# Hybrid layer: gated linear attention, windowed attention, convolution, merge, layer norm

A Trainium2 kernel in Tile, and a series of changes to it. Each change is traced through the code, then its result is given.

Every projection except the last 512 columns of `w_out` runs through `gemm`, which loads 8 KiB-per-partition weight granules, splits each half into a rounded `hi` and a remainder `lo` on ScalarE and VectorE, and accumulates three products per k tile in two PSUM banks of `accp`. The recurrent branch `hgrn` and the attention branch `attn` are generators, and `pump()` advances the first queued one after each half granule, so their steps are placed between projection matmuls. `hgrn` builds a causal weight matrix `st` level by level, with h = 1 to 64 and `s01` for h = 128, from prefix and suffix log sums, and PSUM banks of the four-slot tag `bg` carry its products. The merge stage gates three branch projections, sums them into `ms`, and `w_out` with a residual and a layer norm gives the output. Tile orders all engines by tile accesses and by the slots of each tag, of which `w8` has twelve.

## The inputs

The reference program's inputs, by name, type and shape:

~~~text
x: float32 [1, 256, 2048]
w_in: float32 [1, 2048, 16896]
w_proj_hgrn: float32 [1, 1024, 2048]
w_proj_attn: float32 [1, 1024, 2048]
w_proj_conv: float32 [1, 1024, 2048]
w_out: float32 [1, 2048, 2048]
lb_param: float32 [1, 1024]
hgrn_norm_g: float32 [1, 1024]
attn_sinks: float32 [1, 16]
conv_w: float32 [1, 3, 1024]
rel_bias: float32 [32, 16]
ln_g: float32 [1, 2048]
ln_b: float32 [1, 2048]
~~~

## The kernel

This version passes the check below.

~~~python
import math
from contextlib import ExitStack
import numpy as np
import concourse.bass as bass
import concourse.tile as tile
from concourse import mybir
from concourse.masks import make_identity
F32 = mybir.dt.float32
F32R = mybir.dt.float32r
U8 = mybir.dt.uint8
AF = mybir.ActivationFunctionType
ALU = mybir.AluOpType
AX = mybir.AxisListType
P = 128
T = 256
D = 2048
KT = D // P
NC = 512
HW = 1024
HD = 128
AH = 16
DH = 64
KVH = 4
ALPHA = 2.0 ** 0.25
LN_EPS = 1e-5
RMS_EPS = 1e-6
NEG = -3.0e38
LEVELS = (4, 8, 16)
EYE, NEAR, FAR, MASKS = 0, {1: 128, 2: 192}, 320, 512
BIG = 2.0 ** 64
LN_BIG = 64.0 * math.log(2.0)
HALF = 1024
W2 = 8
WARM = 2
POOL = 512
AI, AG = 0, 2
AQ, AFG, BQ, BG, BK, BV = 0, 4, 8, 12, 16, 17
CB, CC, CX, CG = 18, 22, 26, 30
MA, MB, MC = 34, 42, 50
def hybrid_kernel(ctx, tc, a, out):
    nc = tc.nc
    PSUM = bass.MemoryType.PSUM
    const = ctx.enter_context(tc.tile_pool(name="const", bufs=1))
    rawp = ctx.enter_context(tc.tile_pool(name="rawp", bufs=3))
    hip = ctx.enter_context(tc.tile_pool(name="hip", bufs=4))
    lop = ctx.enter_context(tc.tile_pool(name="lop", bufs=4))
    w8 = ctx.enter_context(tc.tile_pool(name="w8", bufs=12))
    w4 = ctx.enter_context(tc.tile_pool(name="w4", bufs=7))
    sm = ctx.enter_context(tc.tile_pool(name="sm", bufs=4))
    drp = ctx.enter_context(tc.tile_pool(name="drp", bufs=1, space=bass.MemoryType.DRAM))
    accp = ctx.enter_context(tc.tile_pool(name="accp", bufs=4, space=PSUM))
    bgp = ctx.enter_context(tc.tile_pool(name="bgp", bufs=4, space=PSUM))
    def t8(shape, name, dt=F32):
        return w8.tile(shape, dt, tag="w8", name=name)
    def t4(shape, name, dt=F32):
        return w4.tile(shape, dt, tag="w4", name=name)
    def t2(shape, name, dt=F32):
        return w4.tile(shape, dt, tag="w2", name=name, bufs=W2)
    def bank(name):
        return bgp.tile([P, NC], F32, tag="bg", name=name)
    def f32(ap):
        return ap.bitcast(F32)
    xs = [t8([P, 4, 2, T], f"xs{i}", F32R) for i in range(4)]
    def split_to(dst, src):
        nc.scalar.copy(out=dst[:, :, 0], in_=src)
        nc.vector.tensor_sub(out=dst[:, :, 1], in0=src, in1=f32(dst[:, :, 0]))
    def load_x(k0, n):
        xr = t4([P, n, T], f"xr{k0}")
        nc.sync.dma_start(out=xr, in_=a["xT"][:, k0 : k0 + n])
        return xs[k0 // 4][:, k0 % 4 : k0 % 4 + n], xr
    tasks = []
    def pump(n=1):
        while n and tasks:
            try:
                next(tasks[0])
                n -= 1
            except StopIteration:
                tasks.pop(0)
    def load_granule(src):
        raw = rawp.tile([P, 2, HALF], F32, tag="raw", name="raw")
        nc.sync.dma_start(out=raw, in_=src.rearrange("p (s n) -> p s n", s=2))
        return raw
    def split_w(r, hi=None, lo=None):
        hi = hi if hi is not None else hip.tile([P, HALF], F32R, tag="hi", name="hi")
        lo = lo if lo is not None else lop.tile([P, HALF], F32R, tag="lo", name="lo")
        nc.scalar.copy(out=hi, in_=r)
        nc.vector.tensor_sub(out=lo, in0=r, in1=f32(hi))
        return hi, lo
    def first_granule(src, k0, pieces):
        raw = rawp.tile([P, 2 * HALF], F32, tag="raw", name="raw")
        loaded = []
        at = 0
        for n in pieces:
            x = load_x(k0 + at, n)
            c = slice(at * NC, (at + n) * NC)
            nc.sync.dma_start(out=raw[:, c], in_=src[:, c])
            loaded.append((x, c))
            at += n
        halves = []
        for x, c in loaded:
            split_to(*x)
            if c.start % HALF == 0:
                halves.append((hip.tile([P, HALF], F32R, tag="hi", name="hi"), lop.tile([P, HALF], F32R, tag="lo", name="lo")))
            w = slice(c.start % HALF, c.start % HALF + c.stop - c.start)
            split_w(raw[:, c], *[y[:, w] for y in halves[-1]])
        return halves
    def accumulators():
        return [accp.tile([P, NC], F32, tag="acc", name="acc") for _ in range(2)]
    def rows(acc, xk, hi, lo, ts, first, last):
        nc.tensor.matmul(out=acc, lhsT=xk[:, 0, ts], rhs=hi, start=first, stop=False)
        nc.tensor.matmul(out=acc, lhsT=xk[:, 1, ts], rhs=hi, start=False, stop=False)
        nc.tensor.matmul(out=acc, lhsT=xk[:, 0, ts], rhs=lo, start=False, stop=last)
    def columns(acc, xk, hi, lo, first, last):
        if not first:
            nc.tensor.matmul(out=acc[:, :T], lhsT=lo, rhs=xk[:, 0], start=False, stop=False)
        nc.tensor.matmul(out=acc, lhsT=hi, rhs=xk, start=first, stop=last)
        if first:
            nc.tensor.matmul(out=acc[:, :T], lhsT=lo, rhs=xk[:, 0], start=False, stop=False)
    def gemm(src, xs, n, major, first=None):
        acc = accumulators()
        per = HALF // n
        kt = src.shape[0] * 2 * per
        k = 0
        for g in range(src.shape[0]):
            if first:
                halves = first_granule(src[g], k, first[g])
            else:
                raw = load_granule(src[g])
            for s in range(2):
                hi, lo = halves[s] if first else split_w(raw[:, s])
                for j in range(per):
                    xk = xs[k // 4][:, k % 4]
                    for b in range(2):
                        c = slice(b * P, b * P + P)
                        if major == "rows":
                            w = slice(j * n, j * n + n)
                            rows(acc[b][:, :n], xk, hi[:, w], lo[:, w], c, k == 0, k == kt - 1)
                        else:
                            w = slice(j * n + b * P, j * n + b * P + P)
                            columns(acc[b], xk, hi[:, w], lo[:, w], k == 0, k == kt - 1)
                    k += 1
                pump()
        return acc
    def rows512(c, first=None):
        return gemm(a["w_rows"][c], xs, NC, "rows", first)
    def columns256(c):
        return gemm(a["w_cols"][c], xs, T, "columns")
    def total(out, acc, p=slice(0, P)):
        rest = sm.tile([P, T], F32, name="rest", bufs=3)
        nc.scalar.copy(out=rest[p], in_=acc[p, T:])
        nc.vector.tensor_add(out=out, in0=acc[p, :T], in1=rest[p])
    def swish(out, x, scale=1.0):
        nc.scalar.activation(out=out, in_=x, func=AF.Sigmoid)
        nc.vector.scalar_tensor_tensor(out=out, in0=x, scalar=scale, in1=out, op0=ALU.mult, op1=ALU.mult)
    def constants():
        c = {}
        c["ident"] = const.tile([P, P], F32, name="ident")
        make_identity(nc, c["ident"])
        one = t2([P, P], "one")
        nc.vector.memset(one, 1.0)
        c["ones"] = const.tile([P, P], F32R, name="ones")
        nc.vector.tensor_copy(out=c["ones"], in_=one)
        c["mhalf"] = const.tile([P, 8], F32, name="mhalf")
        nc.vector.memset(c["mhalf"], -0.5)
        c["lnw"] = const.tile([P, 1], F32, name="lneps")
        nc.vector.memset(c["lnw"], LN_EPS)
        c["mask"] = const.tile([P, MASKS], U8, name="mask")
        mask = t4([P, MASKS], "maskf")
        nc.sync.dma_start(out=mask, in_=a["mask"])
        nc.vector.tensor_copy(out=c["mask"], in_=mask)
        c["gn"] = const.tile([P, HW], F32, name="gn")
        nc.sync.dma_start(out=c["gn"], in_=a["hgrn_norm_g"].partition_broadcast(P))
        c["cw"] = const.tile([P, 8, 3], F32, name="cw")
        nc.sync.dma_start(out=c["cw"], in_=a["conv_w"])
        c["sink"] = const.tile([P, AH], F32, name="sink")
        nc.sync.dma_start(out=c["sink"], in_=a["attn_sinks"].partition_broadcast(P))
        c["nsink"] = const.tile([P, AH], F32, name="nsink")
        nc.vector.tensor_scalar_mul(c["nsink"], c["sink"], -1.0)
        lbp = sm.tile([P, 8], F32, name="lbp")
        nc.sync.dma_start(out=lbp, in_=a["lb_param"])
        e = sm.tile([P, 8], F32, name="lbe")
        nc.vector.tensor_sub(out=e, in0=lbp, in1=lbp)
        nc.scalar.activation(out=e, in_=e, func=AF.Exp)
        r = sm.tile([P, 8], F32, name="lbr")
        nc.vector.reciprocal(out=r, in_=e)
        nc.vector.tensor_mul(out=e, in0=e, in1=r)
        c["lb"] = const.tile([P, 8], F32, name="lb")
        nc.vector.tensor_sub(out=c["lb"], in0=e, in1=e)
        c["oml"] = const.tile([P, 8], F32, name="oml")
        nc.vector.tensor_scalar(out=c["oml"], in0=c["lb"], scalar1=-1.0, scalar2=1.0,
                                op0=ALU.mult, op1=ALU.add)
        return c
    def load_bias(c):
        rb = sm.tile([32, AH], F32, name="rb")
        nc.gpsimd.dma_start(out=rb, in_=a["rel_bias"])
        oh = t4([32, 384], "oh")
        nc.gpsimd.dma_start(out=oh, in_=a["onehot"])
        neg = t4([AH, 384], "neg")
        nc.gpsimd.dma_start(out=neg, in_=a["negmask"].partition_broadcast(AH))
        ps = bank("bias_ps")
        nc.tensor.matmul(out=ps[:AH, :384], lhsT=rb, rhs=oh, start=True, stop=True)
        nc.vector.tensor_add(out=neg, in0=ps[:AH, :384], in1=neg)
        dr = drp.tile([AH, 384], F32, name="bias_dr")
        nc.gpsimd.dma_start(out=dr, in_=neg)
        c["bias"] = dr
    def transpose_pairs(srcs, name):
        for i in range(0, len(srcs), 2):
            ps = bank(name)
            for j in range(2):
                for t in range(2):
                    o = (2 * j + t) * P
                    nc.tensor.transpose(out=ps[:, o : o + P], in_=srcs[i + j][t], identity=C["ident"])
            yield i, ps.rearrange("p (j t) -> p j t", j=2)
    def rows_out(acc, name, silu=False):
        y = t4([P, 2, NC], name)
        for t in range(2):
            if silu:
                swish(y[:, t], acc[t])
            else:
                nc.scalar.copy(out=y[:, t], in_=acc[t])
        return y
    def forget(hf, u, f, acc):
        for b in range(2):
            total(f[:, b], acc[b])
        nc.scalar.activation(out=f, in_=f, func=AF.Sigmoid)
        for b in range(2):
            h = 4 * hf + 2 * u + b
            nc.vector.tensor_scalar(out=f[:, b], in0=f[:, b], scalar1=C["oml"][:, h : h + 1],
                                    scalar2=C["lb"][:, h : h + 1], op0=ALU.mult, op1=ALU.add)
    def hgrn(hf, fk, q, v, gate):
        f, k = fk[:, 0], fk[:, 1]
        nc.vector.tensor_scalar(out=k, in0=f, scalar1=-1.0, scalar2=1.0, op0=ALU.mult, op1=ALU.add)
        yield
        ps_ = t8([P, 2, 4, T], "PS")
        pre, suf = ps_[:, 0], ps_[:, 1]
        big = t4([P, 4, T], "big")
        nc.vector.tensor_scalar(out=big, in0=f, scalar1=2.0**-32, scalar2=BIG, op0=ALU.is_lt, op1=ALU.mult)
        nc.vector.scalar_tensor_tensor(out=pre, in0=big, scalar=1.0, in1=f, op0=ALU.max, op1=ALU.mult)
        nc.scalar.activation(out=pre, in_=pre, func=AF.Ln)
        yield
        nc.vector.scalar_tensor_tensor(out=pre, in0=big, scalar=-LN_BIG / BIG, in1=pre, op0=ALU.mult, op1=ALU.add)
        nc.gpsimd.memset(suf, 0.0)
        yield
        st = t8([P, 4, 2, P], "st")
        nc.gpsimd.memset(st, 0.0)
        kp = t8([P, 2, 4, T], "kp")
        nc.gpsimd.memset(kp, 0.0)
        def near(e, dst, mask):
            hi, lo = t2([P, 512], "nh", F32R), t2([P, 512], "nl", F32R)
            nc.scalar.copy(out=hi, in_=e)
            nc.vector.tensor_sub(out=lo, in0=e, in1=f32(hi))
            yield
            ps = bank("near")
            nc.tensor.matmul(out=ps, lhsT=C["ones"], rhs=hi, start=True, stop=False)
            nc.tensor.matmul(out=ps, lhsT=C["ones"], rhs=lo, start=False, stop=True)
            r = mask.shape[-1]
            nc.vector.copy_predicated(out=dst, mask=mask, data=ps.rearrange("p (x b r) -> p x b r", x=dst.shape[1], r=r))
        for i in range(2):
            e = t2([P, 2, T], "e")
            nc.vector.tensor_mul(out=e, in0=q[:, 2 * i : 2 * i + 2], in1=k[:, 2 * i : 2 * i + 2])
            yield from near(e.rearrange("p h t -> p (h t)"), st[:, 2 * i : 2 * i + 2].rearrange("p h t (o r) -> p (h t) o r", o=1),
                 C["mask"][:, EYE : EYE + P].rearrange("p (a o r) -> p a o r", a=1, o=1).to_broadcast([P, 4, 1, P]))
            yield
        s01 = None
        for n, h in enumerate((1, 2, 4, 8, 16, 32, 64, 128)):
            nb = T // (2 * h)
            def halves(x, h=h):
                y = x.rearrange("p h t -> p (h t)").rearrange("p (b two r) -> p b two r", two=2, r=h)
                return y[:, :, 0], y[:, :, 1]
            qlo, qup = halves(q)
            klo, kup = halves(k)
            plo, pup = halves(pre)
            slo, sup = halves(suf)
            flo, fup = halves(f)
            qc = t2([P, 4, P], "qc")
            qv = qc.rearrange("p h t -> p (h t)").rearrange("p (b r) -> p b r", r=h)
            kk = kp[:, n % 2]
            if h == 1:
                nc.vector.tensor_mul(out=qv, in0=qup, in1=fup)
                kv = klo
            else:
                eu = t2([P, 512], "eu")
                el = t2([P, 512], "el")
                euv = eu.rearrange("p (b r) -> p b r", r=h)
                elv = el.rearrange("p (b r) -> p b r", r=h)
                nc.scalar.activation(out=euv, in_=pup, func=AF.Exp)
                nc.scalar.activation(out=elv, in_=slo, func=AF.Exp)
                nc.vector.tensor_mul(out=qv, in0=qup, in1=euv)
                kv = elv if h == 2 else halves(kk)[0]
                nc.vector.tensor_mul(out=kv, in0=klo, in1=elv)
            if h < 128:
                nc.vector.tensor_add(out=slo, in0=slo, in1=pup[:, :, h - 1 : h].to_broadcast([P, 4 * nb, h]))
                nc.vector.tensor_add(out=pup, in0=pup, in1=plo[:, :, h - 1 : h].to_broadcast([P, 4 * nb, h]))
            yield
            if h < 128:
                b = 64 // h
                dst = st.rearrange("p h t (b two r) -> p (h t) b two r", two=2, r=h)[:, :, :, 1]
            if h <= 2:
                for j in range(h):
                    e = t2([P, 512], "e")
                    nc.vector.tensor_mul(out=e.rearrange("p (b r) -> p b r", r=h), in0=qv,
                                         in1=kv[:, :, j : j + 1].to_broadcast([P, 4 * nb, h]))
                    yield from near(e, dst, C["mask"][:, NEAR[h] + 64 * j : NEAR[h] + 64 * j + 64]
                         .rearrange("p (a b r) -> p a b r", a=1, r=h).to_broadcast([P, 8, b, h]))
                    yield
                continue
            ps = bank("lev")
            if 32 <= h < 128:
                for hd in range(4):
                    for t in range(2):
                        for i in range(b):
                            s_ = slice(2 * h * i, 2 * h * i + h)
                            o = (2 * hd + t) * h
                            nc.tensor.matmul(out=ps[s_, o : o + h],
                                             lhsT=kk[:, hd, t * P + s_.start : t * P + s_.stop],
                                             rhs=qc[:, hd, t * 64 + i * h : t * 64 + i * h + h], start=True, stop=True)
                for i in range(b):
                    s_ = slice(2 * h * i, 2 * h * i + h)
                    nc.scalar.copy(out=dst[s_, :, i], in_=ps[s_, : 8 * h].rearrange("p (x r) -> p x r", x=8))
            elif h < 128:
                for hd in range(4):
                    for t in range(2):
                        o = (2 * hd + t) * 16
                        for i in range(4):
                            nc.tensor.matmul(out=ps[32 * i : 32 * i + 32, o : o + 16],
                                             lhsT=kk[:, hd, t * P + 32 * i : t * P + 32 * i + 32],
                                             rhs=qc[:, hd, t * 64 + 16 * i : t * 64 + 16 * i + 16],
                                             start=True, stop=True)
                for i in range(4):
                    r_ = slice(32 * i, 32 * i + 32)
                    m = (C["mask"][r_, FAR + 64 * (n - 2) + 16 * i : FAR + 64 * (n - 2) + 16 * i + 16]
                         .rearrange("p (a b r) -> p a b r", a=1, r=h).to_broadcast([32, 8, 16 // h, h]))
                    nc.vector.copy_predicated(out=dst[r_, :, 16 // h * i : 16 // h * (i + 1)], mask=m,
                                              data=ps[r_, : 8 * 16].rearrange("p (x b r) -> p x b r", x=8, r=h))
            else:
                for hd in range(4):
                    nc.tensor.matmul(out=ps[:, hd * P : hd * P + P], lhsT=kk[:, hd, 0:P], rhs=qc[:, hd],
                                     start=True, stop=True)
                s01 = t2([P, 4, P], "s01")
                nc.scalar.copy(out=s01, in_=ps.rearrange("p (h t) -> p h t", h=4))
            yield
        ss = sm.tile([P, 8], F32, name="ss")
        pvs = []
        for t in range(2):
            ps = bank("pv")
            for hd in range(4):
                c = slice(hd * P, hd * P + P)
                if t:
                    nc.tensor.matmul(out=ps[:, c], lhsT=s01[:, hd], rhs=v[:, 0, c], start=True, stop=False)
                nc.tensor.matmul(out=ps[:, c], lhsT=st[:, hd, t], rhs=v[:, t, c], start=(t == 0), stop=True)
            for hd in range(4):
                sq = sm.tile([P, P], F32, name="sq", bufs=1)
                nc.scalar.activation(out=sq, in_=ps[:, hd * P : hd * P + P], func=AF.Square,
                                     accum_out=ss[:, 4 * t + hd : 4 * t + hd + 1])
            pvs.append(ps)
            yield
        nc.vector.tensor_scalar(out=ss, in0=ss, scalar1=1.0 / HD, scalar2=RMS_EPS, op0=ALU.mult, op1=ALU.add)
        rs = sm.tile([P, 8], F32, name="rs")
        nc.gpsimd.tensor_tensor(out=rs, in0=ss, in1=C["mhalf"], op=ALU.pow)
        o = t4([P, 2, NC], "oa")
        for t in range(2):
            for hd in range(4):
                c = slice(hd * P, hd * P + P)
                nc.vector.scalar_tensor_tensor(out=o[:, t, c], in0=pvs[t][:, c], scalar=rs[:, 4 * t + hd : 4 * t + hd + 1],
                                               in1=gate[:, t, c], op0=ALU.mult, op1=ALU.mult)
        yield
        outs["a"].append(t8([P, 4, 2, T], "oa", F32R))
        for i, ps in transpose_pairs([[o[:, t, h * P : h * P + P] for t in range(2)] for h in range(4)], "oaT"):
            split_to(outs["a"][hf][:, i : i + 2], ps)
            yield
    def attn(hf, q, kz, v, gate):
        bias = t8([P, 8, 256], "bias")
        dr = C["bias"]
        nc.gpsimd.dma_start(
            out=bias, in_=bass.AP(dr.tensor, dr.offset + hf * 8 * 384, [[1, P], [384, 8], [1, 256]]))
        bias = bias.rearrange("p (two x) k -> p x two k", two=2)
        yield
        yield
        y = t4([P, 4, T], "yb")
        hh = slice(8 * hf, 8 * hf + 8)
        sink = C["sink"][:, hh].rearrange("p (two x) -> p x two", two=2)
        nsink = C["nsink"][:, hh].rearrange("p (two x) -> p x two", two=2)
        for blk in range(2):
            nk = 128 * (blk + 1)
            for g in range(2):
                xx = slice(2 * g, 2 * g + 2)
                s = t4([P, 2, 2, nk], "s")
                for x in range(2):
                    if x == 0 or blk:
                        ps = bank("sc")
                    o_ = (x * 2 * nk) % NC
                    for i, (m, n) in enumerate(((0, 0), (1, 0), (0, 1))):
                        nc.tensor.matmul(out=ps[:, o_ : o_ + 2 * nk], lhsT=q[:, 2 * g + x, m, blk * P : blk * P + P],
                                         rhs=kz[n][:, hf, :, 0:nk], start=(i == 0), stop=(i == 2))
                    if blk:
                        nc.vector.scalar_tensor_tensor(
                            out=s[:, x], in0=ps.rearrange("p (two k) -> p two k", two=2), scalar=DH**-0.5,
                            in1=bias[:, 2 * g + x, :, nk - 1 :: -1], op0=ALU.mult, op1=ALU.add)
                if not blk:
                    for x in range(2):
                        nc.vector.scalar_tensor_tensor(
                            out=s[:, x], in0=ps[:, x * 256 : x * 256 + 256].rearrange("p (two k) -> p two k", two=2),
                            scalar=DH**-0.5, in1=bias[:, 2 * g + x, :, nk - 1 :: -1], op0=ALU.mult, op1=ALU.add)
                nm = sm.tile([P, 2, 2], F32, name="nm")
                nc.vector.tensor_reduce(out=nm, in_=s, op=ALU.max, axis=AX.X, negate=True)
                nc.vector.tensor_tensor(out=nm, in0=nm, in1=nsink[:, xx], op=ALU.min)
                es = sm.tile([P, 2, 2], F32, name="es")
                nc.vector.tensor_add(out=es, in0=nm, in1=sink[:, xx])
                den = sm.tile([P, 2, 2], F32, name="den")
                nc.scalar.activation(out=es, in_=es, func=AF.Exp)
                for x in range(2):
                    for w in range(2):
                        nc.scalar.activation(out=s[:, x, w], in_=s[:, x, w], func=AF.Exp, bias=nm[:, x, w : w + 1],
                                             accum_out=den[:, x, w : w + 1])
                nc.vector.tensor_add(out=den, in0=den, in1=es)
                nc.vector.reciprocal(out=den, in_=den)
                nc.vector.tensor_mul(out=s, in0=s, in1=den.rearrange("p x (w o) -> p x w o", o=1)
                                     .to_broadcast([P, 2, 2, nk]))
                yield
                yield
                yield
                pT = [t4([P, blk + 1, NC], "pT", F32R) for _ in range(2)]
                for j in range(blk + 1):
                    ps = bank("pT")
                    for x in range(4):
                        nc.tensor.transpose(out=ps[:, x * P : x * P + P], in_=s[:, x // 2, x % 2, j * P : j * P + P],
                                            identity=C["ident"])
                    nc.scalar.copy(out=pT[0][:, j], in_=ps)
                    nc.vector.tensor_sub(out=pT[1][:, j], in0=ps, in1=f32(pT[0][:, j]))
                yield
                yield
                ps = bank("pvb")
                c = slice(hf * P, hf * P + P)
                for j in range(blk + 1):
                    for i, (m, n) in enumerate(((0, 0), (1, 0), (0, 1))):
                        nc.tensor.matmul(out=ps, lhsT=v[m][:, j, c], rhs=pT[n][:, j],
                                         start=(j == 0 and i == 0), stop=(j == blk and i == 2))
                for w in range(2):
                    r = slice(64 * w, 64 * w + 64)
                    q_ = slice(blk * P, blk * P + P)
                    nc.vector.tensor_mul(out=y[r, xx, q_], in0=ps[r].rearrange("p (x two q) -> p x two q", x=2, two=2)[:, :, w],
                                         in1=gate[r, xx, q_])
                yield
        outs["b"].append(t8([P, 4, 2, T], "ob", F32R))
        split_to(outs["b"][hf], y)
    def conv(u):
        acc = columns256(CC + u)
        h = t2([P, 2, T], "hc")
        for b in range(2):
            total(h[:, b], acc[b])
        acc = columns256(CX + u)
        y = t2([P, 2, T], "yc")
        for b in range(2):
            total(y[:, b], acc[b])
        hp = t4([P, 2, T + 2], "hp")
        nc.vector.memset(hp[:, :, 0:2], 0.0)
        nc.vector.tensor_mul(out=hp[:, :, 2:], in0=h, in1=y)
        for b in range(2):
            w = C["cw"][:, 2 * u + b]
            nc.scalar.mul(out=y[:, b], in_=hp[:, b, 0:T], mul=w[:, 0:1])
            for j in (1, 2):
                nc.vector.scalar_tensor_tensor(out=y[:, b], in0=hp[:, b, j : j + T], scalar=w[:, j : j + 1],
                                               in1=y[:, b], op0=ALU.mult, op1=ALU.add)
        acc = columns256(CG + u)
        for b in range(2):
            total(h[:, b], acc[b])
        g = t2([P, 2, T], "gc")
        swish(g, h)
        nc.vector.tensor_mul(out=y, in0=y, in1=g)
        acc = columns256(CB + u)
        for b in range(2):
            total(h[:, b], acc[b])
        nc.vector.tensor_mul(out=y, in0=y, in1=h)
        if u % 2 == 0:
            outs["c"].append(t8([P, 4, 2, T], "oc", F32R))
        split_to(outs["c"][-1][:, 2 * (u % 2) : 2 * (u % 2) + 2], y)
    C = {}
    outs = {"a": [], "b": [], "c": []}
    warm = t2([P, NC], "warm")
    nc.vector.memset(warm, 0.0)
    ps = bank("warm")
    for _ in range(WARM):
        nc.tensor.matmul(out=ps, lhsT=warm[:, :P], rhs=warm, start=True, stop=True)
    first = ((1, 1, 2), (2, 2), (2, 2), (2, 2))
    for hf in range(2):
        v = rows_out(rows512(AI + hf, None if hf else first), "va")
        q = t4([P, 4, T], "qa")
        for u in range(2):
            acc = columns256(AQ + 2 * hf + u)
            qr = t2([P, 2, T], "qr")
            for b in range(2):
                total(qr[:, b], acc[b])
            swish(q[:, 2 * u : 2 * u + 2], qr, HD**-0.5)
        if hf == 0:
            C.update(constants())
        fk = t8([P, 2, 4, T], "fk")
        for u in range(2):
            forget(hf, u, fk[:, 0, 2 * u : 2 * u + 2], columns256(AFG + 2 * hf + u))
        gate = rows_out(rows512(AG + hf), "ga", silu=True)
        nc.gpsimd.tensor_mul(out=gate, in0=gate,
                             in1=C["gn"][:, hf * NC : hf * NC + NC].rearrange("p (o n) -> p o n", o=1)
                             .to_broadcast([P, 2, NC]))
        tasks.append(hgrn(hf, fk, q, v, gate))
    conv(0)
    load_bias(C)
    acc = gemm(a["w_cols"][BV], xs, T, "rows")
    vb = t4([P, 2, 2, KVH * DH], "vb", F32R)
    vb = [vb[:, i] for i in range(2)]
    for t in range(2):
        nc.scalar.copy(out=vb[0][:, t], in_=acc[t][:, 0:T])
        nc.vector.tensor_sub(out=vb[1][:, t], in0=acc[t][:, 0:T], in1=f32(vb[0][:, t]))
    acc = columns256(BK)
    kr = t2([P, 2, T], "kr")
    kz = [t8([P, 2, 2, T], f"kz{i}", F32R) for i in range(2)]
    for b in range(2):
        nc.gpsimd.memset(f32(kz[b]), 0.0)
        total(kr[:, b], acc[b])
    for w in range(2):
        r = slice(64 * w, 64 * w + 64)
        nc.scalar.copy(out=kz[0][r, :, w], in_=kr[r])
        nc.vector.tensor_sub(out=kz[1][r, :, w], in0=kr[r], in1=f32(kz[0][r, :, w]))
    for hf in range(2):
        gate = t4([P, 4, T], "gb")
        for u in range(2):
            acc = columns256(BG + 2 * hf + u)
            gr = t2([P, 2, T], "gr")
            for b in range(2):
                total(gr[:, b], acc[b])
            swish(gate[:, 2 * u : 2 * u + 2], gr)
        q = t8([P, 4, 2, T], "qb", F32R)
        for u in range(2):
            acc = columns256(BQ + 2 * hf + u)
            qr = t2([P, 2, T], "qr")
            for b in range(2):
                total(qr[:, b], acc[b])
            split_to(q[:, 2 * u : 2 * u + 2], qr)
        tasks.append(attn(hf, q, kz, vb, gate))
    for u in range(1, 4):
        conv(u)
    pump(100)
    ms = []
    branches = ((MA, "w_proj_hgrn", "a"), (MB, "w_proj_attn", "b"), (MC, "w_proj_conv", "c"))
    for d in range(8):
        m = t2([P, 2, T], "merged")
        for n, (mc, wp, br) in enumerate(branches):
            acc = columns256(mc + d)
            sg = t2([P, 2, T], "sg")
            for b in range(2):
                total(sg[:, b], acc[b])
            nc.scalar.activation(out=sg, in_=sg, func=AF.Sigmoid)
            acc = gemm(a[wp][d], outs[br], T, "columns")
            y = m if n == 0 else t2([P, 2, T], "y")
            for b in range(2):
                total(y[:, b], acc[b])
            nc.vector.tensor_mul(out=y, in0=y, in1=sg)
            if n:
                nc.vector.tensor_add(out=m, in0=m, in1=y)
        if d % 2 == 0:
            ms.append(t8([P, 4, 2, T], "m", F32R))
        split_to(ms[-1][:, 2 * (d % 2) : 2 * (d % 2) + 2], m)
    xr = [t8([P, D], f"xres{t}") for t in range(2)]
    z = xr
    for t in range(2):
        nc.scalar.dma_start(out=xr[t], in_=a["x"][t * P : t * P + P])
    lg, lb = t8([P, D], "lg"), t8([P, D], "lbt")
    nc.scalar.dma_start(out=lg, in_=a["ln_g"].partition_broadcast(P))
    nc.scalar.dma_start(out=lb, in_=a["ln_b"].partition_broadcast(P))
    stats = [sm.tile([P, 8, 6], F32, name=f"stats{t}", bufs=1) for t in range(2)]
    def residual(t, c, acc):
        nc.vector.scalar_tensor_tensor(out=z[t][:, c], in0=xr[t][:, c], scalar=ALPHA, in1=acc,
                                       op0=ALU.mult, op1=ALU.add)
        for at in range(c.start, c.stop, T):
            nc.vector.bn_stats(out=stats[t][:, at // T], in_=z[t][:, at : at + T])
    def layer_norm(t):
        mv = sm.tile([P, 2], F32, name="mv")
        nc.vector.bn_aggr(out=mv, in_=stats[t])
        neg = sm.tile([P, 1], F32, name="nmean")
        nc.vector.tensor_scalar_mul(neg, mv[:, 0:1], -1.0)
        rstd = sm.tile([P, 1], F32, name="rstd")
        nc.scalar.activation(out=rstd, in_=mv[:, 1:2], func=AF.Sqrt, bias=C["lnw"])
        nc.vector.reciprocal(out=rstd, in_=rstd)
        pools = [slice(0, POOL // 2), slice(POOL // 2, POOL)]
        for c in pools:
            nc.scalar.activation(out=z[t][:, c], in_=z[t][:, c], func=AF.Identity, bias=neg)
            nc.gpsimd.tensor_mul(out=z[t][:, c], in0=z[t][:, c], in1=lg[:, c])
        step = (D - POOL) // 3
        for c in pools[:1] + [slice(at, at + step) for at in range(POOL, D, step)] + pools[1:]:
            y = z[t][:, c]
            if c in pools:
                nc.scalar.mul(out=y, in_=y, mul=rstd)
                nc.gpsimd.tensor_add(out=y, in0=y, in1=lb[:, c])
            else:
                nc.vector.scalar_tensor_tensor(out=y, in0=y, scalar=mv[:, 0:1], in1=lg[:, c],
                                               op0=ALU.subtract, op1=ALU.mult)
                nc.vector.scalar_tensor_tensor(out=y, in0=y, scalar=rstd, in1=lb[:, c], op0=ALU.mult, op1=ALU.add)
            (nc.scalar if c in pools else nc.sync).dma_start(out=out[t * P : t * P + P, c], in_=y)
    for n in range(3):
        acc = gemm(a["w_out"][n], ms, NC, "rows")
        for t in range(2):
            residual(t, slice(n * NC, n * NC + NC), acc[t])
    parts = []
    for g in range(4):
        raw = load_granule(a["w_out"][3, g])
        for s in range(2):
            if g >= 2:
                parts.append(split_w(raw[:, s]))
            else:
                if s == 0:
                    h8, l8 = t8([P, 2, HALF], "h8", F32R), t8([P, 2, HALF], "l8", F32R)
                parts.append(split_w(raw[:, s], h8[:, s], l8[:, s]))
    for t, at, n in ((0, 0, NC), (1, 0, T), (1, T, T)):
        acc = accp.tile([P, NC], F32, tag="acc", name="acc")[:, :n]
        for k in range(KT):
            hi, lo = parts[k // 2]
            w = slice(k % 2 * NC + at, k % 2 * NC + at + n)
            rows(acc, ms[k // 4][:, k % 4], hi[:, w], lo[:, w], slice(t * P, t * P + P), k == 0, k == KT - 1)
        residual(t, slice(3 * NC + at, 3 * NC + at + n), acc)
        if at + n == NC:
            layer_norm(t)
def _weights(w, n):
    k, m = w.shape
    per = 2 * HALF // n
    return np.ascontiguousarray(
        w.reshape(k // (P * per), per, P, m // n, n).transpose(3, 0, 2, 1, 4)
    ).reshape(m // n, k // (P * per), P, 2 * HALF)
def _w_in(w):
    segment = lambda at, width: w[:, at : at + width]
    in_rows = [segment(2048, HW), segment(3072, HW)]
    in_cols = [segment(0, HW), segment(1024, HW), _paired(segment(4096, HW)), _paired(segment(5632, HW)),
               segment(5120, 256), segment(5376, 256), segment(6656, 4 * HW), segment(10752, 3 * D)]
    return (np.concatenate([_weights(x, NC) for x in in_rows]), np.concatenate([_weights(x, T) for x in in_cols]))
def _paired(w):
    k = w.shape[0]
    return w.reshape(k, 2, 2, 4, DH).transpose(0, 1, 3, 2, 4).reshape(k, HW)
def _shape_constants():
    n_buckets, max_distance = 32, 128
    dist = np.arange(128)
    exact = n_buckets // 2
    logd = (np.log(np.maximum(dist, 1).astype(np.float32) / np.float32(exact))
            / np.float32(math.log(max_distance / exact))).astype(np.float32)
    large = exact + (logd * np.float32(n_buckets - exact)).astype(np.int32)
    bucket = np.where(dist < exact, dist, np.minimum(large, n_buckets - 1))
    onehot = np.zeros((32, 384), np.float32)
    negmask = np.full((384,), NEG, np.float32)
    for r in range(128):
        onehot[bucket[r], 127 + r] = 1.0
        negmask[127 + r] = 0.0
    mask = np.zeros((P, MASKS), np.float32)
    mask[:, EYE : EYE + P] = np.eye(P)
    for c in range(64):
        for h in (1, 2):
            for j in range(h):
                mask[2 * h * (c // h) + j, NEAR[h] + 64 * j + c] = 1
        for n, h in enumerate(LEVELS):
            b = c // h
            mask[2 * h * b : 2 * h * b + h, FAR + 64 * n + c] = 1
    return onehot, negmask, mask
def kernel(**inputs):
    import concourse.bacc as bacc
    from concourse.bass_utils import run_bass_kernel_spmd
    i = {k: np.asarray(v) for k, v in inputs.items()}
    onehot, negmask, mask = _shape_constants()
    x = np.ascontiguousarray(i["x"][0])
    w_rows, w_cols = _w_in(i["w_in"][0])
    arrays = {
        "x": x,
        "xT": np.ascontiguousarray(x.T.reshape(KT, P, T).transpose(1, 0, 2)),
        "w_rows": w_rows,
        "w_cols": w_cols,
        "w_proj_hgrn": _weights(i["w_proj_hgrn"][0], T),
        "w_proj_attn": _weights(_paired(i["w_proj_attn"][0].T).T, T),
        "w_proj_conv": _weights(i["w_proj_conv"][0], T),
        "w_out": _weights(i["w_out"][0], NC),
        "lb_param": np.ascontiguousarray(i["lb_param"][0].reshape(8, P).T),
        "hgrn_norm_g": np.ascontiguousarray(i["hgrn_norm_g"][0]),
        "attn_sinks": np.ascontiguousarray(i["attn_sinks"][0]),
        "conv_w": np.ascontiguousarray(i["conv_w"][0].reshape(3, 8, P).transpose(2, 1, 0)),
        "rel_bias": np.ascontiguousarray(i["rel_bias"]),
        "ln_g": np.ascontiguousarray(i["ln_g"][0]),
        "ln_b": np.ascontiguousarray(i["ln_b"][0]),
        "onehot": onehot,
        "negmask": negmask,
        "mask": mask,
    }
    nc = bacc.Bacc("TRN2", target_bir_lowering=False, num_devices=1)
    aps = {
        k: nc.dram_tensor(f"in_{k}", v.shape, mybir.dt.from_np(v.dtype), kind="ExternalInput").ap()
        for k, v in arrays.items()
    }
    out = nc.dram_tensor("out", (T, D), F32, kind="ExternalOutput").ap()
    with tile.TileContext(nc) as tc, ExitStack() as ctx:
        hybrid_kernel(ctx, tc, aps, out)
    r = run_bass_kernel_spmd(nc, [{f"in_{k}": v for k, v in arrays.items()}], core_ids=[0])
    return r.results[0]["out"].reshape(1, T, D)
~~~

## The check

Each version is built for the chip and then run in the instruction-level simulator with its race detector on. The run must end, and the outputs must be finite and agree with the reference within bounds. A version can fail by a data race (a PSUM bank conflict among them), a semaphore race, a deadlock, NaN or inf, wrong values, a read of memory that it has not written, or a refusal by the build. The simulator fills memory that was never written with NaN and refuses most reads of bytes that still belong to an earlier tile. Tile gives a tile its slot at its first write; tiles of one tag take their slots in the order in which the code first writes them, while other ready work may be reordered; a deadlock over slots is found when the kernel is built.

## Change 1, to the kernel above

~~~diff
--- before.py
+++ after.py
@@ -320,8 +320,8 @@
             elif h < 128:
                 for hd in range(4):
                     for t in range(2):
-                        o = (2 * hd + t) * 16
                         for i in range(4):
+                            o = (2 * hd + t) * 64 + 16 * i
                             nc.tensor.matmul(out=ps[32 * i : 32 * i + 32, o : o + 16],
                                              lhsT=kk[:, hd, t * P + 32 * i : t * P + 32 * i + 32],
                                              rhs=qc[:, hd, t * 64 + 16 * i : t * 64 + 16 * i + 16],
~~~

The change gives each quarter i of the h = 4, 8, 16 level matmuls its own 16 columns of `ps`, within a 64-column group per head and block. Two things are to be checked: whether each `copy_predicated` reads in `ps` the columns its quarter's matmuls wrote, and whether the new offsets `o` keep every output within one PSUM bank without overlapping another.

At h = 4, the first level to enter this branch, quarter i writes `ps[32 * i : 32 * i + 32, o : o + 16]` with `o = (2 * hd + t) * 64 + 16 * i`. For i = 0, on partitions 0 to 31, the eight head-and-block pairs write columns 0–15, 64–79, 128–143 and so on to 448–463. The copy still takes `data=ps[r_, : 8 * 16]`, which is columns 0–127 read as eight groups of 16. Of these, only 0–15 and 64–79 were written on those partitions; 16–63 and 80–127 were not.

The offsets themselves are legal. The largest end is 448 + 48 + 16 = 512 fp32 columns, one bank, and groups within a quarter lie 64 apart, so none overlap.

`ps = bank("lev")` takes one of the four `bg` slots, through which five `near` banks have passed: two for `EYE`, one for h = 1 and two for h = 2. Each filled all 512 columns. The first `copy_predicated` therefore reads bytes that still belong to an earlier tile, which the simulator refuses; a chip would copy stale sums into `st`.

Verdict: it reads memory that it has not written, or goes out of bounds.

Result: the version read memory that it had not written, or went out of bounds.

~~~text
RuntimeError: Attempt to read data for psum tensor lev_1281 (id: 27) accessed memory that's potentially conflicting with
  - near_990 (line 60, 
~~~

## Change 2, to the kernel above

~~~diff
--- before.py
+++ after.py
@@ -320,18 +320,12 @@
             elif h < 128:
                 for hd in range(4):
                     for t in range(2):
-                        o = (2 * hd + t) * 16
-                        for i in range(4):
-                            nc.tensor.matmul(out=ps[32 * i : 32 * i + 32, o : o + 16],
-                                             lhsT=kk[:, hd, t * P + 32 * i : t * P + 32 * i + 32],
-                                             rhs=qc[:, hd, t * 64 + 16 * i : t * 64 + 16 * i + 16],
-                                             start=True, stop=True)
-                for i in range(4):
-                    r_ = slice(32 * i, 32 * i + 32)
-                    m = (C["mask"][r_, FAR + 64 * (n - 2) + 16 * i : FAR + 64 * (n - 2) + 16 * i + 16]
-                         .rearrange("p (a b r) -> p a b r", a=1, r=h).to_broadcast([32, 8, 16 // h, h]))
-                    nc.vector.copy_predicated(out=dst[r_, :, 16 // h * i : 16 // h * (i + 1)], mask=m,
-                                              data=ps[r_, : 8 * 16].rearrange("p (x b r) -> p x b r", x=8, r=h))
+                        o = (2 * hd + t) * 64
+                        nc.tensor.matmul(out=ps[:, o : o + 64], lhsT=kk[:, hd, t * P : t * P + P],
+                                         rhs=qc[:, hd, t * 64 : t * 64 + 64], start=True, stop=True)
+                m = (C["mask"][:, FAR + 64 * (n - 2) : FAR + 64 * (n - 1)]
+                     .rearrange("p (a b r) -> p a b r", a=1, r=h).to_broadcast([P, 8, b, h]))
+                nc.vector.copy_predicated(out=dst, mask=m, data=ps.rearrange("p (x b r) -> p x b r", x=8, r=h))
             else:
                 for hd in range(4):
                     nc.tensor.matmul(out=ps[:, hd * P : hd * P + P], lhsT=kk[:, hd, 0:P], rhs=qc[:, hd],
~~~

The change replaces the four 32-row matmuls and masked copies of the h = 4, 8, 16 levels with one full-height matmul per head and block and one masked copy. Two things are to be checked: whether the `FAR` mask selects only the rows of each column's own lower half, and whether the matmuls fill every column of `ps` in the order the `data` view reads.

`_shape_constants` sets `mask[2 * h * b : 2 * h * b + h, FAR + 64 * n + c] = 1` with b = c // h, and `LEVELS` puts h = 4, 8, 16 at n = 0, 1, 2. In `hgrn` these levels have n = 2, 3, 4, so `FAR + 64 * (n - 2)` starts the right 64 columns, and the last ends at 320 + 192 = 512. Column c is upper-half position 2hb + h + c % h, and the set rows are the h lower-half positions of its own block. Those rows of `kk` are freshly written at this level by `halves(kk)[0]`; products with other rows, including values left from h = 4 when h = 16 reuses `kp[:, 0]`, are masked out.

Each of the eight matmuls writes all 128 partitions of columns `o : o + 64` with `o = (2 * hd + t) * 64`. Eight times 64 is 512, so the whole bank is written before the copy. The view's x index is 2·hd + t, which is also the `(h t)` order of `dst`, and its (b, r) index is c. Each matmul has `start=True` on separate columns and none accumulates, so clearing bits loses no data.

Verdict: it passes the check.

Result: the version passed the check.

## Change 3, to the kernel above

~~~diff
--- before.py
+++ after.py
@@ -33,10 +33,9 @@
 W2 = 8
 WARM = 2
 POOL = 512
-AI, AG = 0, 2
+AI, AG, MA, MB, MC = 0, 2, 4, 8, 12
 AQ, AFG, BQ, BG, BK, BV = 0, 4, 8, 12, 16, 17
 CB, CC, CX, CG = 18, 22, 26, 30
-MA, MB, MC = 34, 42, 50
 def hybrid_kernel(ctx, tc, a, out):
     nc = tc.nc
     PSUM = bass.MemoryType.PSUM
@@ -539,25 +538,29 @@
         conv(u)
     pump(100)
     ms = []
+    def turn(m):
+        dst = t8([P, 4, 2, T], "m", F32R)
+        ms.append(dst)
+        yield
+        for i, ps in transpose_pairs([[m[:, t, c * P : c * P + P] for t in range(2)] for c in range(4)], "mT"):
+            split_to(dst[:, i : i + 2], ps)
+            yield
     branches = ((MA, "w_proj_hgrn", "a"), (MB, "w_proj_attn", "b"), (MC, "w_proj_conv", "c"))
-    for d in range(8):
-        m = t2([P, 2, T], "merged")
+    for d in range(4):
+        m = t4([P, 2, NC], "merged")
         for n, (mc, wp, br) in enumerate(branches):
-            acc = columns256(mc + d)
-            sg = t2([P, 2, T], "sg")
-            for b in range(2):
-                total(sg[:, b], acc[b])
-            nc.scalar.activation(out=sg, in_=sg, func=AF.Sigmoid)
-            acc = gemm(a[wp][d], outs[br], T, "columns")
-            y = m if n == 0 else t2([P, 2, T], "y")
-            for b in range(2):
-                total(y[:, b], acc[b])
-            nc.vector.tensor_mul(out=y, in0=y, in1=sg)
-            if n:
-                nc.vector.tensor_add(out=m, in0=m, in1=y)
-        if d % 2 == 0:
-            ms.append(t8([P, 4, 2, T], "m", F32R))
-        split_to(ms[-1][:, 2 * (d % 2) : 2 * (d % 2) + 2], m)
+            acc = rows512(mc + d)
+            sg = t4([P, 2, NC], "sg")
+            for t in range(2):
+                nc.scalar.activation(out=sg[:, t], in_=acc[t], func=AF.Sigmoid)
+            acc = gemm(a[wp][d], outs[br], NC, "rows")
+            for t in range(2):
+                if n:
+                    nc.vector.tensor_mul(out=sg[:, t], in0=acc[t], in1=sg[:, t])
+                    nc.vector.tensor_add(out=m[:, t], in0=m[:, t], in1=sg[:, t])
+                else:
+                    nc.vector.tensor_mul(out=m[:, t], in0=acc[t], in1=sg[:, t])
+        tasks.append(turn(m))
     xr = [t8([P, D], f"xres{t}") for t in range(2)]
     z = xr
     for t in range(2):
@@ -625,9 +628,9 @@
     ).reshape(m // n, k // (P * per), P, 2 * HALF)
 def _w_in(w):
     segment = lambda at, width: w[:, at : at + width]
-    in_rows = [segment(2048, HW), segment(3072, HW)]
+    in_rows = [segment(2048, HW), segment(3072, HW), segment(10752, 3 * D)]
     in_cols = [segment(0, HW), segment(1024, HW), _paired(segment(4096, HW)), _paired(segment(5632, HW)),
-               segment(5120, 256), segment(5376, 256), segment(6656, 4 * HW), segment(10752, 3 * D)]
+               segment(5120, 256), segment(5376, 256), segment(6656, 4 * HW)]
     return (np.concatenate([_weights(x, NC) for x in in_rows]), np.concatenate([_weights(x, T) for x in in_cols]))
 def _paired(w):
     k = w.shape[0]
@@ -667,9 +670,9 @@
         "xT": np.ascontiguousarray(x.T.reshape(KT, P, T).transpose(1, 0, 2)),
         "w_rows": w_rows,
         "w_cols": w_cols,
-        "w_proj_hgrn": _weights(i["w_proj_hgrn"][0], T),
-        "w_proj_attn": _weights(_paired(i["w_proj_attn"][0].T).T, T),
-        "w_proj_conv": _weights(i["w_proj_conv"][0], T),
+        "w_proj_hgrn": _weights(i["w_proj_hgrn"][0], NC),
+        "w_proj_attn": _weights(_paired(i["w_proj_attn"][0].T).T, NC),
+        "w_proj_conv": _weights(i["w_proj_conv"][0], NC),
         "w_out": _weights(i["w_out"][0], NC),
         "lb_param": np.ascontiguousarray(i["lb_param"][0].reshape(8, P).T),
         "hgrn_norm_g": np.ascontiguousarray(i["hgrn_norm_g"][0]),
~~~

The change computes the merge stage in 512-column row-major blocks, repacks its weights, and transposes each `merged` tile into `ms` through queued `turn` tasks. Two things are to be checked: whether the last `turn` appends and fills `ms[3]` before the `w_out` `gemm` reaches it, and whether the `w8` tiles, in their new order of first writes, can all obtain slots.

`turn` first appends `dst`, then makes two `split_to` steps, so it has three yields. The last one is queued before `gemm(a["w_out"][0], ms, NC, "rows")`, whose four granules of two halves call `pump()` eight times, once per two k tiles. After k = 1 it appends `ms[3]`, after k = 3 it fills k tiles 0–1 of it, and after k = 5 tiles 2–3. The gemm indexes `ms[3]` at k = 12. Earlier turns have 36 pumps in the next d, so `ms` keeps its order.

During the merge `w8` holds four `xs` and six `outs` tiles; `ms[0]` and `ms[1]` make twelve. `ms[2]`, first written during d = 3, waits for a slot of `outs["a"]`. The gemm that last reads `outs["a"]` needs only `xs`-side work, `raw`, `hi`, `lo`, `acc` and `w4` tiles, so it proceeds and releases two.

The following first writes are two `xres`, `lg`, `lbt`, `ms[3]`, and four `h8`/`l8` tiles. With `ms[2]` that is ten, and the ten `xs` and `outs` slots are released by d = 3 matmuls that read none of these ten new tiles.

Verdict: it passes the check.

Result: the version passed the check.

## Change 4, on top of change 3

~~~diff
--- before.py
+++ after.py
@@ -670,9 +670,9 @@
         "xT": np.ascontiguousarray(x.T.reshape(KT, P, T).transpose(1, 0, 2)),
         "w_rows": w_rows,
         "w_cols": w_cols,
-        "w_proj_hgrn": _weights(i["w_proj_hgrn"][0], NC),
-        "w_proj_attn": _weights(_paired(i["w_proj_attn"][0].T).T, NC),
-        "w_proj_conv": _weights(i["w_proj_conv"][0], NC),
+        "w_proj_hgrn": _weights(i["w_proj_hgrn"][0], T),
+        "w_proj_attn": _weights(_paired(i["w_proj_attn"][0].T).T, T),
+        "w_proj_conv": _weights(i["w_proj_conv"][0], T),
         "w_out": _weights(i["w_out"][0], NC),
         "lb_param": np.ascontiguousarray(i["lb_param"][0].reshape(8, P).T),
         "hgrn_norm_g": np.ascontiguousarray(i["hgrn_norm_g"][0]),
~~~

The change packs `w_proj_hgrn`, `w_proj_attn` and `w_proj_conv` in blocks of `T` columns instead of `NC`. Two things are to be checked: whether the packed layout matches the slices that `gemm(a[wp][d], outs[br], NC, "rows")` takes of each granule, and whether `kt`, derived from `src.shape[0]`, covers all eight k tiles of `outs[br]`.

`_weights(w, n)` puts `per = 2 * HALF // n` k tiles of n columns side by side in each 2048-column granule. With n = T that is eight tiles of 256 columns. `gemm(a[wp][d], outs[br], NC, "rows")` slices the granule as four tiles of 512: half s and step j take 512 columns as the weights of k = 2s + j. Those columns really hold k tiles 4s + 2j and 4s + 2j + 1 of one 256-column block. So `xk` for k = 1 meets the weights of k tiles 2 and 3, and even at k = 0 the upper 256 columns come from k tile 1.

The packed array for K = 1024 has 1024 // (128 · 8) = 1 granule per block, so `src.shape[0]` is 1 and `kt = src.shape[0] * 2 * per` is 1 · 2 · 2 = 4. The sum stops at k = 3 and `outs[br][1]` is never multiplied.

The array has eight blocks and d runs to 3, so blocks 4–7, output columns 1024–2047, are not used either. Every read is in bounds and every `acc` column is written, so the values are finite, but each projection is wrong and so is `m`.

Verdict: it gives wrong values.

Result: the version gave wrong values.

~~~text
output 0 (1, 256, 2048): relative error 7.766e-01 (under 2e-2 is asked for); farthest at (0, 233, 420): -6.184029579162598 for 6.077234268188477
~~~
